# A change to a kernel

A Trainium2 kernel in raw Bass. Each change is traced through the code before it is run; then its result is given, and at the end why.

## The inputs

From the reference program:

~~~python
D_MODEL = 2048
BATCH = 1
SEQ = 256
DEPTH = 2
N_MEM = 256
EPS = 1e-6
SC_WIDTH = 1024
SC_KERNEL = 3
SSD_HEADS = 32
SSD_HEAD_DIM = 64
SSD_WIDTH = SSD_HEADS * SSD_HEAD_DIM
SSD_STATE = 128
SSD_GROUPS = 4
SSD_CONV = 4
SSD_CHUNK = 128
SSD_CONV_DIM = SSD_WIDTH + 2 * SSD_GROUPS * SSD_STATE
DT_MIN = 0.001
DT_MAX = 0.1
MLA_HEADS = 16
MLA_Q_RANK = 768
MLA_KV_RANK = 512
MLA_NOPE = 128
MLA_ROPE = 64
MLA_V = 128
MLA_WIDTH = MLA_HEADS * MLA_V
ROPE_THETA = 10000.0
Q_BLOCK = 128
MEM_HEADS = 4
MEM_HEAD_DIM = 128
MEM_WIDTH = MEM_HEADS * MEM_HEAD_DIM
EVEN_SPLITS = (SC_WIDTH, SC_WIDTH, SC_WIDTH, SC_WIDTH,
               SSD_WIDTH, SSD_CONV_DIM, SSD_HEADS, MEM_WIDTH, MEM_WIDTH)
EVEN_IN = sum(EVEN_SPLITS)
EVEN_OUT = SC_WIDTH + SSD_WIDTH + MEM_WIDTH
ODD_SPLITS = (MLA_Q_RANK, MLA_KV_RANK, MLA_ROPE, MLA_WIDTH, MEM_WIDTH, MEM_WIDTH)
ODD_IN = sum(ODD_SPLITS)
ODD_OUT = MLA_WIDTH + MEM_WIDTH
DEPTH_2 = 1
CHUNK = 64
N_MIXERS = 4
D_FF = 4 * D_MODEL
LRU_C = 8.0
def setup_inputs(seed=0):
    out = dict(first_inputs(seed))
    for name, value in second_inputs(seed + 1).items():
        if name != "x":
            out[name + "_2"] = value
    return out
def setup_inputs(seed=0):
    import zlib
    import numpy as np
    out = dict(_drawn_inputs(seed))
    spreads = {}
    factors = {'mem_norm_w': 8.0,
     'ssd_conv_b': 4.463,
     'norm1_w': 4.374,
     'mla_q_norm_w': 8.0,
     'mla_kv_norm_w': 6.811,
     'norm2_2': 3.304,
     'final_norm_2': 2.883,
     'ret_gn_gain_2': 5.112}
    for name, (base, spread) in spreads.items():
        noise = np.random.default_rng([zlib.crc32(name.encode()), seed]).standard_normal(out[name].shape)
        drawn = base * np.exp(spread * noise) if base else spread * noise
        out[name] = __import__('jax').numpy.asarray(drawn.astype(out[name].dtype))
    for name, factor in factors.items():
        out[name] = (out[name] * factor).astype(out[name].dtype)
    return out
~~~

## The kernel

This version passes the check below. Parts that the changes do not touch are left out, as marked.

~~~python
from contextlib import ExitStack
import numpy as np
import concourse.bass as bass
from concourse import mybir
P = 128
T = 256
D = 2048
EPS = 1e-6
AHEAD = 2
HALF = 8
F32 = mybir.dt.float32
F32R = mybir.dt.float32r
# ... lines 13 to 15 left out
AX = mybir.AxisListType
GROUPS = 4
MEM_SCALE = 128 ** -0.5
# ... lines 19 to 22 left out
PHASES = {
    "mem": ([16] * 8, 2),
    "gate": ([16] * 4, 8),
    "gate_out": ([16] * 4, 2),
    "ssd": ([16] * 12, 4),
# ... lines 28 to 31 left out
    "mla": ([6, 6, 6, 8, 8, 16, 8, 8], 8),
# ... lines 33 to 38 left out
for _b in range(FF_BLOCKS):
    PHASES[f"up{_b}"] = ([16] * 4, 4)
    PHASES[f"down{_b}"] = ([16] * 4, 4)
ORDER = list(PHASES)
PARTS = {
    "latent_q": [("latent", 1, j) for j in range(4)] + [("latent_tail", 0, j) for j in range(2)],
    "memq0": [("memq", 0, j) for j in range(4)],
    "latent_kv": [("latent", 0, j) for j in range(4)] + [("latent_tail", 0, 2)],
# ... lines 47 to 66 left out
class Count:
# ... lines 68 to 71 left out
    def slot(self, j, n):
        assert self.per % n == 0
        return (self.first + j) % n
    def half(self, j, h, lead=0):
# ... lines 76 to 79 left out
def build(nc, streams, w_dt, vecs, consts, mla_mask, ret_tab, ret_decay, pos, x, mem, out):
    ctx = ExitStack()
    with ctx:
        def sb(name, shape, dt=F32):
            return ctx.enter_context(nc.sbuf_tensor(name, shape, dt))
        def sem(name):
            return ctx.enter_context(nc.semaphore(name))
        NB = 2
        raw = sb("raw", [P, 4, 16, 128])
        w_hi = sb("w_hi", [P, 4, 8, 128], F32R)
        w_lo = sb("w_lo", [P, 4, 8, 128], F32R)
        hs = sb("hs", [P, 16, 2, T], F32R)
        ys = sb("ys", [P, 20, 2, T], F32R)
# ... lines 93 to 99 stand in the diff
        con = sb("con", [P, NCONST])
        GEN = 4610
        gen = sb("gen", [P, GEN])
        pj = ctx.enter_context(nc.psum_tensor("pj", [P, 2, 512], F32))
# ... lines 104 to 108 left out
        ident, ones, upto, after = (con[:, CONST[n][0]:CONST[n][1]] for n in ("ident", "ones", "upto", "after"))
# ... lines 110 to 124 left out
        outs_per = {f"down{b}": 2 for b in range(FF_BLOCKS)} | {"mem": 6, "ret_a": 10, "ret_b": 10} | {"gate_out": 8, "out0": 4, "out1": 4, "ret_out_a": 4, "ret_out_b": 4, "mla": 8}
# ... lines 126 to 134 left out
        def outputs(name, i=0):
            return Count(first_out[name], outs_per.get(name, len(SHAPES[name][0])) if SHAPES[name][1] > 1 else 0, i)
# ... lines 137 to 142 left out
        def part(name, i, j, h):
# ... lines 144 to 147 left out
            return c, j + AHEAD, 2 * c.slot(j + AHEAD, 2) + h, k if h else 0, max(n, k + 1) if h else min(n, k)
        def by_rows(name, j):
            return name.startswith("down") or (name in ("mem", "ret_a", "ret_b") and 4 <= j < 8)
        def weights(name, i, j, c, p, s, h, a, b):
            last = name.startswith("up") and isinstance(i, int) and i == SHAPES[name][1] - 1 and j >= len(SHAPES[name][0])
            if by_rows(name, j) or last:
                return [raw[:, c.slot(p, 4)].rearrange("p (t k) c -> p t (k c)", t=4)[:, :, 256 * h:256 * h + 256]] + [
                    w[:, s].rearrange("p (t k) c -> p t (k c)", t=4) for w in (w_hi, w_lo)]
            return raw[:, c.slot(p, 4), a:b, :], w_hi[:, s, 0:b - a, :], w_lo[:, s, 0:b - a, :]
        def cut(j, n):
            return n // 2 if j >= 2 and n <= HALF else HALF
        loaded = [sem(f"weights_loaded{s}") for s in range(4)]
        hi_ready = sem("weights_hi_ready")
# ... lines 161 to 167 stand in the diff
            keys_ready kv_spilled kv_free kv_loaded gate_tanh
            y_gate dt_split dt_raw dt_copied dt_logits dt_exp_in dt_exp dt_ready dte_logits dte_ready x_tile x_square
            x_spilled x_loaded acc_ready stat_ready var_ready rsqrt_ready h_hi h_ready conv_begun
# ... lines 171 to 181 left out
        S = {n: sem(n) for n in names}
        block = ctx.enter_context(nc.Block())
        total_panels = p0
        def run(engine, name, body, first=0):
            n = SHAPES[name][1]
            last = n - 1 if name == STEPS[-1] or name.startswith("up") else n
# ... lines 188 to 194 left out
        NORM = {"ssd": 0, "b_latent": 4, "q": 5, "kv": 6, "b_final": 7, "b_ret": 8, "ret_a": 9, "ret_b": 13, "b_mlp": 17}
        RES = ["gate_out", "out0", "out1", "ret_out_a", "ret_out_b"]
# ... lines 197 to 242 left out
        qn_, kn_, vt_, vrow_, zz_, zt_, qr, qro = carve(1024, [512] * 6 + [256] + [256])
# ... lines 244 to 259 left out
        def _(sp):
            def load(name, i, j, reused=True):
# ... lines 262 to 264 left out
                if reused:
                    sp.wait_ge(split_ready, c.half(j - 4, 1))
                if by_rows(name, j):
                    j0 = 0 if name.startswith("down") else 4
                    columns = streams[name][i, :, 2048 * j0:2048 * j0 + 8192].rearrange("p (t k) -> p t k", t=4)
                    sp.dma_start(raw[:, c.slot(j, 4)].rearrange("p (t k) c -> p t (k c)", t=4),
                                 columns[:, :, 512 * (j - j0):512 * (j - j0) + 512]).then_inc(loaded[c.slot(j, 4)], 16)
                    return
                sp.dma_start(raw[:, c.slot(j, 4), 0:size, :].rearrange("p t c -> p (t c)"),
                             streams[stream][turn, :, a:a + 128 * size]).then_inc(loaded[c.slot(j, 4)], 16)
            def mem_columns(c):
                sp.dma_start(mem_rows[:, :, 512 * c:512 * c + 512],
                             mem.rearrange("b (r p) c -> p (b r) c", p=P)[:, :, 512 * c:512 * c + 512]
                             ).then_inc(S[f"mem_rows{c}"], 16)
            for name in STEPS:
                count = len(SHAPES[name][0])
                if name == "mem":
# ... lines 282 to 302 left out
        def _(pool):
            pool.nop().then_inc(S["kv_free"], 1)
            def spill(i):
                pool.wait_ge(evacuated, outputs("mem", i)(5, 1 + NB))
# ... lines 307 to 309 left out
                pool.nop().then_inc(S["kv_free"], 1)
            run(pool, "mem", spill)
# ... lines 312 to 356 left out
            def mla_body(i):
                pool.wait_ge(evacuated, outputs("mla", i)(2, 1 + NB))
# ... lines 359 to 365 left out
            run(pool, "mla", mla_body, 1)
# ... lines 367 to 383 left out
        def _(act):
            A = nc.scalar.activation
            def split(name, i, j, h):
                it = part(name, i, j, h)
                if it:
                    c, p, s, a, b = it
                    act.wait_ge(loaded[c.slot(p, 4)], c.filled(p))
                    if h == 0 or (name in ("out0", "out1") and j % 2 == 0) or (name, j) == ("mla", 6) or (by_rows(name, j) and j != 7):
# ... lines 392 to 405 stand in the diff
                act.wait_ge(S["var_ready"], k)
                A(y, v, ACT.Ln)
                act.drain()
                A(y, y, ACT.Exp, scale=-0.5).then_inc(S["rsqrt_ready"], weight)
# ... lines 410 to 412 left out
            def row_square(k, src, r):
                junk = lat[:, 4 * r:4 * r + 4].rearrange("p a b c -> p (a b c)")
                A(junk, src[:, r], ACT.Square, accum_out=ss[:, 2 * k + r:2 * k + r + 1])
            def row_rsqrt(k, var, rsqrt_):
# ... lines 417 to 419 left out
                A(rs4[:, 2 * k:2 * k + 2], rs4[:, 2 * k:2 * k + 2], ACT.Exp, scale=-0.5).then_inc(S[rsqrt_], 1)
            def hi_columns(g, dst, w):
                act.wait_ge(S["transposed"], g + 1)
                for u in range(2):
                    c = 2 * g + u
                    A(dst[:, c, 0], mx[:, g % 6, T * u:T * (u + 1)], ACT.Copy, scale=V(w, c)).then_inc(S["part_hi"], 1)
            def first_split(s):
                if s % 2 == 0:
                    act.wait_ge(loaded[s // 2], 16)
                A(w_hi[:, s], raw[:, s // 2, HALF * (s % 2):HALF * (s % 2) + HALF], ACT.Copy).then_inc(hi_ready, 1)
# ... lines 430 to 433 left out
                    first_split(g // 4 * 2)
                    first_split(g // 4 * 2 + 1)
            def mem_body(i):
# ... lines 437 to 443 stand in the diff
                    split("mem", i, j, 1)
                    if i == 0 and j < 2:
# ... lines 446 to 457 left out
                    for c in H0.get((i, j), ()):
                        act.wait_ge(S["x_normed"], c + 1)
                        A(hs[:, c, 0], x_norm[:, c], ACT.Copy).then_inc(S["x_hi"], 1)
                    if i == 1 and j == 0:
                        act.dma_start(wdt[:], w_dt).then_inc(S["wdt_loaded"], 16)
                    if i == 1 and j == 4:
                        act.wait_ge(S["wdt_loaded"], 16)
                        A(wd[:, :, 0:32], wdt[:], ACT.Copy).then_inc(S["dt_split"], 1)
            for i in range(2):
                mem_body(i)
            def gate_body(i):
                for j in range(4):
                    if j == 1:
# ... lines 471 to 477 stand in the diff
            A(dtl[0:64], mx[0:64, 1], ACT.Copy).then_inc(S["dt_copied"], 1)
            def gate_out_body(i):
                for j in range(4):
                    if i == 1 and j == 2:
                        act.wait_ge(S["dte_logits"], 1)
# ... lines 483 to 496 stand in the diff
            def residual(name, ppo):
                gains, column_gain = NEXT.get(name, ([], None))
                def body(i):
                    for j in range(len(SHAPES[name][0])):
# ... lines 501 to 507 stand in the diff
                                act.wait_ge(S["x_tile"], i * 4 + (RES[name] + o + 1))
                            for k, gain in enumerate(gains):
                                ins = A(sq[k][o % 2], xT[:, i * 4 + o], ACT.Square, scale=dyn(gain, i, o))
                                if k == len(gains) - 1:
                                    ins.then_inc(S["x_square"], 1)
                            if column_gain:
                                A(hs[:, i * 4 + o, 0], xT[:, i * 4 + o], ACT.Copy,
                                  scale=dyn(column_gain, i, o)).then_inc(S["h_hi"], 1)
# ... lines 516 to 518 left out
            def mem_exp(c, heads, scores, probs, vh, values_):
                for u in range(heads):
                    A(vh[u].rearrange("p (m c) -> p m c", m=2), values_(u), ACT.Copy)
                    act.wait_ge(S["mem_shift"], c(u, 1))
                    for q in range(2):
                        A(probs[u][:, T * q:T * q + T], scores(u)[:, T * q:T * q + T], ACT.Exp, scale=MEM_SCALE,
                          bias=mstat[:, 4 * u + q:4 * u + q + 1], accum_out=mstat[:, 4 * u + 2 + q:4 * u + 3 + q])
                    act.drain().then_inc(S["mem_probs"], 1)
            def ssd_body(i):
                O = outputs("ssd", i)
                M = Count(0, 1, i)
                for j in range(12):
                    if j == 6:
                        act.wait_ge(S["cb_ready"], i * 1 + 1)
                        A(brow, mx[:, 0, 256:384], ACT.Copy).then_inc(S["brow_ready"], 1)
                        act.wait_ge(S["mem_pt"], M(0, 1))
                        A(pt_s, mx[:, 4], ACT.Copy).then_inc(S["mem_pt_copied"], 1)
                    if 2 <= j <= 7:
                        w = VEC["ssd_conv"][0] + 5 * (j - 2)
                        act.wait_ge(evacuated, O(j - 1, 1 + NB))
                        A(th[j % 2], cp[j % 2][:, 0:256], ACT.Identity, scale=vec[:, bass.ds(i * 30 + w, 1)],
                          bias=vec[:, bass.ds(i * 30 + (w + 4), 1)]).then_inc(S["conv_begun"], 1)
                    if 3 <= j <= 6:
# ... lines 542 to 544 left out
                        for h in range(4):
                            w = em[r][:, 128 * h:128 * h + 128]
                            A(w, w, ACT.Relu, scale=-1.0,
                              bias=cum[:, bass.ds(i * 8 + (32 * (r // 2) + 4 * (r % 2) + h), 1)])
                        act.drain()
                        A(em[r], em[r], ACT.Exp, scale=-1.0).then_inc(S["decay_ready"], 1)
# ... lines 551 to 556 left out
                    if j >= 8:
                        act.wait_ge(evacuated, O(j - 1, 1 + NB))
                        A(sz[:, j - 8], cp[j % 2][:, 3:259], ACT.Tanh, scale=0.5).then_inc(S["z_tanh"], 1)
                    if j == 10:
                        act.wait_ge(S["state_ready"], i * 1 + 1)
                        A(state, mx[:, 5], ACT.Copy).then_inc(S["state_copied"], 1)
# ... lines 563 to 567 left out
                    split("ssd", i, j, 0)
                    if 2 <= j <= 7:
                        act.wait_ge(S["conv_done"], i * 6 + (j - 1))
# ... lines 571 to 579 stand in the diff
                for n in range(4):
                    act.wait_ge(S["ssd_y"], i * 4 + n + 1)
                    A(ys[:, i * 4 + 4 + n, 0], xs[:, n], ACT.Copy).then_inc(S["y_ssd_hi"], 1)
            act.wait_ge(S["x_spilled"], 32)
            run(act, "ssd", ssd_body)
            residual("out0", 2)
            def lat_squares(k, dst, c, n):
                act.wait_ge(S["latent_ready"], k)
                A(dst, lraw[:, c:c + n], ACT.Square).then_inc(S["latent_squares"], 1)
            def lat_high(k, c, n):
                act.wait_ge(S["lat_scaled"], k)
                for t in range(c, c + n):
                    A(lat[:, t, 0], lraw[:, t], ACT.Copy, scale=V("kv_norm", t)).then_inc(S["lat_hi"], 1)
            def latent_q():
                for j in range(6):
                    if j == 2:
                        act.wait_ge(S["x_spilled"], 48)
                        lat_squares(1, qsq[0], 4, 2)
                    if j == 4:
                        lat_squares(2, qsq[1], 6, 2)
# ... lines 600 to 606 stand in the diff
                        A(sinT, ang, ACT.Sin)
                        A(cosT, ang, ACT.Sin, scale=0.5)
                        act.drain().then_inc(S["sin_ready"], 1)
            def latent_kv():
                for j in range(5):
                    if j == 4:
                        lat_squares(4, kvsq, 0, 4)
# ... lines 614 to 620 stand in the diff
                        lat_high(2, 6, 2)
                    if j == 2:
                        lat_high(3, 8, 2)
            def mem_turned(i):
                M = Count(4, 2, i)
                for u in range(2):
                    act.wait_ge(S["mem_pt"], M(u, 1))
                    A(pt_m[:, 512 * u:512 * u + 512], mx[:, turned_in[i][u]], ACT.Copy).then_inc(S["mem_pt_copied"], 1)
            def memq_body(i):
                name = f"memq{i}"
                M = Count(4, 2, i)
                for j in range(4):
                    split(name, 0, j, 0)
                    if j == 3:
                        for u in range(2):
                            act.wait_ge(S["mem_shift"], M(u, 1))
                            for q in range(2):
                                A(p_m[:, 512 * u + T * q:512 * u + T * q + T], mx[:, u, T * q:T * q + T], ACT.Exp,
                                  scale=MEM_SCALE, bias=mstat[:, 4 * u + q:4 * u + q + 1],
                                  accum_out=mstat[:, 4 * u + 2 + q:4 * u + 3 + q])
                            act.drain().then_inc(S["mem_probs"], 1)
# ... lines 642 to 648 stand in the diff
                    if i == 1 and j == 0:
                        rsqrt(NORM["kv"] + 1, lnv, lny)
                    if i == 1 and j == 2:
                        lat_high(4, 0, 4)
                act.wait_ge(evacuated, outputs(name)(3, 1 + NB))
                A(mt_m, mz_m, ACT.Tanh, scale=0.5).then_inc(S["mz_tanh"], 1)
            latent_q()
            act.wait_ge(S["kv_loaded"], 16)
            memq_body(0)
            latent_kv()
            memq_body(1)
            def mla_body(i, opening=False):
                O = outputs("mla", i)
                for j in range(8):
                    if opening and j == 6:
                        mem_turned(1)
                    if j == 6:
                        act.wait_ge(S["mla_shift"], i * 1 + 1)
                        for u in range(2):
                            for q, a, b in ((0, 0, 128), (1, 128, 384)):
                                k = 2 * u + q
                                e = s_[:, 384 * u + a:384 * u + b]
                                A(e, e, ACT.Exp, scale=MLA_SCALE, bias=pstat[:, k:k + 1],
# ... lines 672 to 694 stand in the diff
            mla_body(0, True)
            run(act, "mla", mla_body, 1)
            residual("out1", 2)
            def ret_body(name, first):
                def body(i, opening=False):
                    O = outputs(name, i)
                    for j in range(12):
                        if j == 9:
# ... lines 703 to 705 left out
                            A(kv[:, 0:1024], o_psum, ACT.Copy).then_inc(S["ret_o"], 1)
                        if j >= 9:
                            n = j - 9
                            act.wait_ge(evacuated, O(j - 3, 1 + NB))
                            A(th_r[:, T * (n % 2):T * (n % 2) + T], sg_r[:, n], ACT.Tanh,
                              scale=0.5).then_inc(S["ret_tanh"], 1)
                        if j == 10:
                            rsqrt(i * 1 + (NORM[name] + 1), vt_r[:, 0:256], vt_r[:, 256:512])
                        split(name, i, j, 0)
                        if j == 11:
# ... lines 716 to 722 stand in the diff
                        split(name, i, j, 1)
                        if opening and j == 0:
                            rsqrt(NORM["b_ret"] + 1, nv2, ny2, 2)
                    act.wait_ge(evacuated, O(9, 1 + NB))
                    A(th_r[:, T:2 * T], sg_r[:, 3], ACT.Tanh, scale=0.5).then_inc(S["ret_tanh"], 1)
# ... lines 728 to 733 left out
            def fin_part(i, r):
                return rows[:, r, bass.ds(i * 512, 512)]
            for b in range(FF_BLOCKS):
# ... lines 737 to 743 stand in the diff
                        if b == 0 and j in (1, 2):
                            act.wait_ge(S["rows_turned"], i * 2 + j)
                            A(fin_part(i, j - 1), mx[:, 1 + j], ACT.Copy).then_inc(S["rows_copied"], 1)
                def down_body(i):
                    name = f"down{b}"
                    for j in range(4):
                        split(name, i, j, 0)
                        if j == 3 and name == LAST and isinstance(i, int):
# ... lines 752 to 758 stand in the diff
                            act.wait_ge(S["fin_add"], i * 2 + r + 1)
                            A(fin_junk[r], fin_part(i, r), ACT.Square,
                              accum_out=fin_sum[:, bass.ds(i * 2 + r, 1)]).then_inc(S["fin_square"], 1)
                            if isinstance(i, int):
# ... lines 763 to 767 left out
                                A(fin[:, 4 + r:5 + r], fin[:, 4 + r:5 + r], ACT.Exp,
                                  scale=-0.5).then_inc(S["fin_rsqrt"], 1)
# ... lines 770 to 773 left out
                def fin_scale(r, n):
                    w = rows[:, r, 512 * n:512 * n + 512]
                    A(w, w, ACT.Copy, scale=fin[:, 2 + r:3 + r]).then_inc(S["fin_act"], 1)
                if b == 0:
                    up_body(0, True)
                run(act, f"up{b}", up_body, int(b == 0))
                run(act, f"down{b}", down_body)
        @block.vector
        def _(dve):
            v = nc.vector
            TT, TS, STT = v.tensor_tensor, v.tensor_scalar, v.scalar_tensor_tensor
            def split(name, i, j, h):
                it = part(name, i, j, h)
                if it:
                    c, p, s, a, b = it
                    dve.wait_ge(hi_ready, c.half(p, h))
                    w, hi, lo = weights(name, i, j + AHEAD, c, p, s, h, a, b)
# ... lines 791 to 803 stand in the diff
                dve.drain()
                v.tensor_copy(dst[0], src)
                dve.drain()
                return TT(dst[1], src, dst[0].bitcast(F32), ALU.subtract)
# ... lines 808 to 824 left out
            v.nop().then_inc(evacuated, NB)
# ... lines 826 to 836 left out
            def lo_columns(g, dst, w):
                for u in range(2):
                    c = 2 * g + u
                    dve.wait_ge(S["part_hi"], 2 * g + 2)
                    STT(out=dst[:, c, 1], in0=mx[:, g % 6, T * u:T * u + T], scalar=V(w, c),
                        in1=dst[:, c, 0].bitcast(F32), op0=ALU.mult, op1=ALU.subtract).then_inc(S["part_taken"], 1)
# ... lines 843 to 857 left out
            def mem_body(i):
                for j in range(8):
# ... lines 860 to 875 left out
                    split("mem", i, j, 0)
                    if j < 4:
                        evac("mem", i, j, keys[:, j])
# ... lines 879 to 882 left out
                    split("mem", i, j, 1)
# ... lines 884 to 904 left out
            def gate_body(i):
# ... lines 906 to 908 left out
                split("gate", i, 0, 0)
                evac("gate", i, 0, z_g)
                split("gate", i, 0, 1)
                split("gate", i, 1, 0)
                evac("gate", i, 1, c_g)
                split("gate", i, 1, 1)
                dve.wait_ge(S["gate_tanh"], i * 1 + 1)
                STT(out=s_g, in0=th_g, scalar=1.0, in1=z_g, op0=ALU.add, op1=ALU.mult)
                split("gate", i, 2, 0)
                evac("gate", i, 2, v_g)
                split("gate", i, 2, 1)
# ... lines 920 to 927 left out
                split("gate", i, 3, 0)
                evac("gate", i, 3, b_g)
                split("gate", i, 3, 1)
# ... lines 931 to 935 left out
            run(dve, "gate", gate_body)
# ... lines 937 to 1011 left out
            def gate_out_body(i):
                for j in range(4):
                    for u in range(2):
                        o = 2 * j + u
                        evac("gate_out", i, o, res[u])
# ... lines 1017 to 1019 left out
                        split("gate_out", i, j, u)
# ... lines 1021 to 1026 left out
            def softmax_shift(M, heads, scores):
                for u in range(heads):
                    dve.wait_ge(S["mem_scores"], M(u, 1))
                    v.reduce_max(mstat[:, 4 * u:4 * u + 2], scores(u).rearrange("p (q k) -> p q k", q=2), AX.X)
# ... lines 1031 to 1045 left out
            def ssd_body(i):
# ... lines 1047 to 1061 left out
                def silu(n):
                    dve.wait_ge(S["conv_tanh"], i * 6 + (n + 1))
                    dst = (bT, cT, xs[:, 0], xs[:, 1], xs[:, 2], xs[:, 3])[n]
# ... lines 1065 to 1191 left out
            def latent_q():
                for j in range(6):
                    split("latent_q", 0, j, 0)
                    if j == 0:
                        inverse_rms(NORM["b_latent"] + 1, 0, D, nv, ny, nt, rstd[:, 0:T])
                    evac("latent_q", 0, j, lraw[:, 4 + j], scale=rstd[:, 0:T], via=(krA, krB)[j % 2])
                    if j % 2:
                        dve.drain().then_inc(S["latent_ready"], 1)
                    split("latent_q", 0, j, 1)
# ... lines 1201 to 1218 left out
            def latent_kv():
                for j in range(5):
                    split("latent_kv", 0, j, 0)
# ... lines 1222 to 1233 left out
                    evac("latent_kv", 0, j, lraw[:, j] if j < 4 else krA, scale=rstd[:, 0:T])
                    if j == 3:
                        dve.drain().then_inc(S["latent_ready"], 1)
                    split("latent_kv", 0, j, 1)
# ... lines 1238 to 1265 left out
            def memq_body(i):
                name = f"memq{i}"
                M = Count(4, 2, i)
                for j in range(4):
# ... lines 1270 to 1288 left out
                    evac(name, 0, j, (mq_m, mz_m)[j // 2][:, T * (j % 2):T * (j % 2) + T], scale=rstd[:, 0:T])
# ... lines 1290 to 1297 left out
            latent_q()
            memq_body(0)
            latent_kv()
# ... lines 1301 to 1311 left out
            def mla_body(i, opening=False):
                for j in range(8):
                    if j == 5:
# ... lines 1315 to 1320 left out
                        v.reduce_max(pm[:, :, 0], s3[:, :, 0:128], AX.X)
                        v.reduce_max(pm[:, :, 1], s3[:, :, 128:384], AX.X)
# ... lines 1323 to 1334 left out
                    if j == 3:
                        evac("mla", i, 3, kn[0])
                    split("mla", i, j, 0)
# ... lines 1338 to 1341 left out
                    if j == 3:
                        evac("mla", i, 4, kn[1])
# ... lines 1344 to 1348 left out
                    elif j < 3:
                        evac("mla", i, j, (qn[0], qn[1], qr)[j])
                        if opening and j == 1:
                            lat_low(8, 2, 2)
                    elif j in (5, 7):
                        g = (j - 5) // 2
                        evac("mla", i, 6 + g, zz_[:, T * g:T * g + T], scale=rstd[:, 0:T])
                    split("mla", i, j, 1)
            mla_body(0, True)
            run(dve, "mla", mla_body, 1)
# ... lines 1359 to 1383 left out
            def ret_body(name, first):
                def body(i, opening=False):
# ... lines 1386 to 1389 left out
                    def rotate(src, dst):
# ... lines 1391 to 1397 left out
                        TT(dst[:, 0:256], t1, t2, ALU.subtract)
# ... lines 1399 to 1402 left out
                        return TT(dst[:, 256:512], t1, t2, ALU.add)
# ... lines 1404 to 1407 left out
                    def gate(n):
# ... lines 1409 to 1411 left out
                    for j in range(12):
# ... lines 1413 to 1416 left out
                            rotate(rq, k_r).then_inc(S["ret_qk"], 1)
                        if j == 6:
                            dve.wait_ge(S["ret_scores"], i * 1 + (first + 1))
# ... lines 1420 to 1426 stand in the diff
                                ins = TS(vrow_r[:, k], vrow_r[:, k], v_mean[:, k:k + 1], None, ALU.add)
                            ins.then_inc(S["ret_vcent"], 1)
                        if j >= 9:
                            gate(j - 9)
# ... lines 1431 to 1452 left out
                        if j >= 8:
                            evac(name, i, j - 2, sg_r[:, j - 8], scale=rstd[:, 0:T])
# ... lines 1455 to 1463 left out
                    gate(3)
# ... lines 1465 to 1473 left out
            for b in range(FF_BLOCKS):
                def up_body(i, opening=False):
                    for j in range(4):
                        split(f"up{b}", i, j, 0)
                        if opening and j == 0:
                            variance(NORM["b_mlp"] + 1, 0, D, up_v)
                        evac(f"up{b}", i, j, up_t[j % 2])
                        split(f"up{b}", i, j, 1)
# ... lines 1482 to 1492 left out
                def down_body(i):
                    name = f"down{b}"
                    O = outputs(name, i)
                    def add(r):
                        dve.wait_ge(output_ready, O(r, 1))
                        w = rows[:, r, bass.ds(i * 512, 512)]
                        TT(w, w, pj[:, O.slot(r, NB)], ALU.add).then_inc(evacuated, 1)
# ... lines 1500 to 1527 left out
                def fin_variance(r):
                    dve.wait_ge(S["fin_square"], 6 + r + 1)
                    v.reduce_sum(fin[:, r:r + 1], fin_sum.rearrange("p (i r) -> p r i", r=2)[:, r], AX.X)
# ... lines 1531 to 1547 left out
                run(dve, f"up{b}", up_body, int(b == 0))
# ... lines 1549 to 1552 left out
        def _(pe):
            mm = nc.tensor.matmul
            def panel(name, i, j, pieces, before={}, mid={}, late=()):
                c, O = panels(name, i), outputs(name, i)
                s = 2 * c.slot(j, 2)
                sizes = SHAPES[name][0]
                started = 2 if j and sizes[j - 1] <= cut(j - 1, sizes[j - 1]) or (name, j) == ("mla", 5) else 1
                half_ = cut(j, sizes[j])
                pe.wait_ge(split_ready, c.half(j, 0))
                for o, moving, at, opens, closes, weight in pieces:
                    k = O.slot(o, NB)
                    if opens:
                        pe.wait_ge(evacuated, O(o, 1))
                    order = [t for t in range(len(moving)) if t not in late] + list(late)
                    for h in (0, 1):
# ... lines 1568 to 1570 left out
                        for n in range(0, len(mine), 2):
                            for t in mine[n:n + 2]:
                                g = int(at + t >= half_)
                                u = at + t - g * half_
                                if g and u == 0:
                                    pe.wait_ge(split_ready, c.half(j, 1))
# ... lines 1577 to 1580 left out
                                ins = mm(pj[:, k], w_hi[:, s + g, u], moving[t], start=opens and t == 0, stop=False)
                                if u == 0 and not (g and late):
                                    ins.then_inc(half_started, 1 if g else started)
                            for t in mine[n:n + 2]:
                                g = int(at + t >= half_)
                                u = at + t - g * half_
                                ins = mm(pj[:, k, 0:T], w_lo[:, s + g, u], moving[t][:, 0], start=False,
# ... lines 1588 to 1590 left out
                    if closes:
                        ins.then_inc(output_ready, weight)
            def row_panel(name, i, j, src, out_, opens, closes, last=False):
                c, O = panels(name, i), outputs(name, i)
                s = 2 * c.slot(j, 2)
# ... lines 1596 to 1599 left out
                pe.wait_ge(split_ready, c.half(j, 0))
                for n, (r, u) in enumerate(order):
                    if n == (2 if opens or last else 4):
                        pe.wait_ge(split_ready, c.half(j, 1))
                    if opens and u == 0:
                        pe.wait_ge(evacuated, O(out_ + r, 1))
                    bank = pj[:, O.slot(out_ + r, NB)]
# ... lines 1607 to 1613 left out
                    if closes and u == 3:
                        ins.then_inc(output_ready, 1)
# ... lines 1616 to 1621 left out
            def transpose_to(dst, src):
                return nc.tensor.transpose(dst, src, ident)
# ... lines 1624 to 1646 left out
            def first_panel():
                c, O = panels("mem", 0), outputs("mem", 0)
                s, k = 2 * c.slot(0, 2), O.slot(0, NB)
                for g in range(6):
                    columns(g)
                pe.wait_ge(evacuated, O(0, 1))
                for g in range(8):
                    if g % 4 == 0:
                        pe.wait_ge(split_ready, c.half(0, g // 4))
# ... lines 1656 to 1664 left out
                ins.then_inc(output_ready, 1)
# ... lines 1666 to 1704 left out
            def sums():
# ... lines 1706 to 1729 left out
            def two_panels(name, src, cut_, wait):
                c, O = panels(name, 0), outputs(name, 0)
                def some(j, a, b):
                    s, k = 2 * c.slot(j, 2), O.slot(j, NB)
                    for t in range(a, b):
                        h, u = t // HALF, t % HALF
                        if u == 0:
                            pe.wait_ge(split_ready, c.half(j, h))
# ... lines 1738 to 1743 left out
                    if b == 16:
                        ins.then_inc(output_ready, 1)
                for j in range(2):
                    pe.wait_ge(evacuated, O(j, 1))
# ... lines 1748 to 1776 left out
            def ssd_body(i):
                O = outputs("ssd", i)
# ... lines 1779 to 1787 left out
                def scores():
                    pe.wait_ge(evacuated, O(0, 1 + NB))
# ... lines 1790 to 1840 left out
            def mem_values(i):
                M = Count(4, 2, i)
                for u in range(2):
                    pe.wait_ge(S["mem_pt_copied"], M(1 if i else u, 1))
                    dst = mx[:, 2, T * u:T * u + T] if i else mx[:, 4 + u, 0:T]
# ... lines 1846 to 1850 left out
            def memq_body(i, inside):
                def scores():
                    pe.wait_ge(evacuated, outputs(f"memq{i}")(1, 1 + NB))
# ... lines 1854 to 1875 left out
            def mla_body(i, opening=False):
                O = outputs("mla", i)
                kv_t, q_t, h_t = tiles(lat, 0, 4), tiles(lat, 4, 10), tiles(hs, 0, 16)
                def scores():
                    pe.wait_ge(S["qk_ready"], i * 1 + 1)
                    for u, kr_ in enumerate((krA, krB)):
                        for q, a, n in ((0, 0, 128), (1, 128, 256)):
                            dst = mx[:, u, a:a + n]
# ... lines 1884 to 1892 left out
                def values_panel():
                    c = panels("mla", i)
                    s, bank = 2 * c.slot(4, 2), pj[:, O.slot(5, NB)]
                    pe.wait_ge(split_ready, c.half(4, 1))
                    pe.wait_ge(evacuated, O(5, 1))
                    for r in range(2):
                        for t in range(4):
                            dst = bank[:, T * r:T * r + T]
# ... lines 1901 to 1906 left out
                    ins.then_inc(output_ready, 1)
# ... lines 1908 to 1931 left out
            def ret_body(name, first):
                def body(i, opening=False):
# ... lines 1934 to 1936 left out
                    def pv():
                        pe.wait_ge(S["ret_vcent"], i * 1 + (first + 1))
                        pe.wait_ge(S["decay_used"], i * 1 + (first + 1))
                        for n in range(4):
                            dst = mx[:, 3 + n // 2, T * (n % 2):T * (n % 2) + T]
# ... lines 1942 to 1970 left out
            def up_panel(name, i, j):
                c, O = panels(name, i), outputs(name, i)
                s, k = 2 * c.slot(j, 2), O.slot(j, NB)
                pe.wait_ge(split_ready, c.half(j, 0))
                pe.wait_ge(evacuated, O(j, 1))
                order = [4 * t + 2 * h + u for h in range(2) for t in range(4) for u in range(2)]
                for n, t in enumerate(order):
                    h, u = n // 8, n % 8
                    if n == 8:
                        pe.wait_ge(split_ready, c.half(j, 1))
# ... lines 1981 to 1984 left out
                ins.then_inc(output_ready, 1)
# ... lines 1986 to 2018 left out
def _stream(name, inp):
# ... lines 2020 to 2024 left out
    up, down = inp["mlp_w_up_2"][0], inp["mlp_w_down_2"][0]
# ... lines 2026 to 2077 left out
def _vectors(inp):
# ... lines 2079 to 2088 left out
    gate = inp["sc_conv_w"]
# ... lines 2090 to 2138 left out
~~~

## The check

Each version is built for the chip and then run in the instruction-level simulator with its race detector on. The run must end, and the outputs must be finite and agree with the reference within bounds. A version can fail by a data race, a semaphore race, a deadlock, NaN or inf, wrong values, a read of memory that it has not written, or a refusal by the build. The simulator fills memory that was never written with NaN and refuses most reads of bytes that still belong to an earlier tile. The race detector takes semaphore waits and drains, with what follows from them, as order. Queue order serves between TensorE's matmuls and transposes, except in the row-tile case below; on another engine it does not order a compute instruction's write after an earlier compute instruction's read, whatever the distance. It also counts as data races, when nothing orders them, two engines on one PSUM bank and 32-partition quadrant, reads included; two matmuls from different row tiles of one tiling mode into one bank and quadrant; and two Pool instructions in which different Q7 cores both read or both write the same 16 partitions, the cores being counted from each operand's start partition. A wait on an engine's compute instruction covers its earlier compute instructions. Most reads of SBUF or PSUM bytes last written under another tensor's name are refused, padding included.

## Change 1, to the kernel above

~~~diff
--- before.py
+++ after.py
@@ -93,7 +93,6 @@
         lat = sb("lat", [P, 10, 2, T], F32R)
         xT = sb("xT", [P, 16, T])
         kv = sb("kv", [P, 2048])
-        half = sb("half", [P, NB, T])
         wdt = sb("wdt", [P, 16, 32])
         small = sb("small", [P, 224])
         vec = sb("vec", [P, NVEC])
@@ -161,7 +160,6 @@
         split_ready = sem("weights_split_ready")
         half_started = sem("half_started")
         output_ready = sem("output_ready")
-        half_copied = sem("half_copied")
         evacuated = sem("evacuated")
         names = """mem_rows0 mem_rows1 mem_rows2 mem_rows3 x_rows con_loaded vec_loaded wdt_loaded mem_squares mem_var mem_rsqrt mem_diag mem_row
             x_squares x_var x_rsqrt x_diag x_row transposed part_hi part_taken x_turned x_copied x_normed x_hi h0_ready
@@ -392,14 +390,13 @@
                         act.wait_ge(half_started, c.half(p - 2, h, 1))
                     w, hi, lo = weights(name, i, j + AHEAD, c, p, s, h, a, b)
                     A(hi, w, ACT.Copy).then_inc(hi_ready, 1)
-            def copy_half(name, i, o, weight=1):
+            def panel_done(name, i, o):
                 c = outputs(name, i)
                 act.wait_ge(output_ready, c(o, 1))
-                A(half[:, c.slot(o, NB)], pj[:, c.slot(o, NB), 0:T], ACT.Copy).then_inc(half_copied, weight)
             def rows_out(name, i, r, dst, scale=1.0, sums=None):
                 O = outputs(name, i)
                 act.wait_ge(output_ready, O(4 + r, 1))
-                A(dst, pj[:, O.slot(4 + r, NB)], ACT.Copy, scale=scale, accum_out=sums).then_inc(half_copied, 1)
+                A(dst, pj[:, O.slot(4 + r, NB)], ACT.Copy, scale=scale, accum_out=sums)
                 act.drain().then_inc(evacuated, 1)
             def rsqrt(k, v, y, weight=1):
                 nc.scalar.preload_act_table_set(LOG_EXP)
@@ -437,7 +434,7 @@
                 for j in range(8):
                     split("mem", i, j, 0)
                     if j < 4:
-                        copy_half("mem", i, j)
+                        panel_done("mem", i, j)
                     if j == 7:
                         for r in range(2):
                             rows_out("mem", i, r, values[:, r], rs4[:, r:r + 1])
@@ -471,7 +468,7 @@
                         act.wait_ge(evacuated, outputs("gate", i)(0, 1 + NB))
                         A(th_g, z_g, ACT.Tanh, scale=0.5).then_inc(S["gate_tanh"], 1)
                     split("gate", i, j, 0)
-                    copy_half("gate", i, j)
+                    panel_done("gate", i, j)
                     split("gate", i, j, 1)
             run(act, "gate", gate_body)
             act.wait_ge(S["dt_raw"], 1)
@@ -483,14 +480,14 @@
                         A(cum_out, mx[0:64, 2, 0:128], ACT.Copy).then_inc(S["cum_ready"], 1)
                         A(cum, mx[:, 1, 64:128], ACT.Copy)
                         A(dte, mx[:, 1, 0:32], ACT.Exp).then_inc(S["dte_ready"], 1)
-                    copy_half("gate_out", i, 2 * j)
+                    panel_done("gate_out", i, 2 * j)
                     split("gate_out", i, j, 0)
                     if i == 0 and j == 1:
                         act.wait_ge(S["dt_exp_in"], 1)
                         A(dtw[2], dtw[1], ACT.Exp)
                         A(ea, vec[:, VEC["a_log"][0]:VEC["a_log"][1]], ACT.Exp)
                         act.drain().then_inc(S["dt_exp"], 1)
-                    copy_half("gate_out", i, 2 * j + 1)
+                    panel_done("gate_out", i, 2 * j + 1)
                     split("gate_out", i, j, 1)
             gate_out_body(0)
             gate_out_body(1)
@@ -501,7 +498,7 @@
                         split(name, i, j, 0)
                         if j % ppo == ppo - 1:
                             o = j // ppo
-                            copy_half(name, i, o)
+                            panel_done(name, i, o)
                         split(name, i, j, 1)
                         if j % ppo == ppo - 1:
                             if gains:
@@ -571,9 +568,10 @@
                         A(th[j % 2], cv[j % 2], ACT.Tanh).then_inc(S["conv_tanh"], 1)
                     if j == 11:
                         rsqrt(i * 1 + 1, r0[:, 0:256], r0[:, 256:512])
-                    copy_half("ssd", i, j)
                     if j == 11:
                         nc.scalar.preload_act_table_set(EXP_TANH)
+                    panel_done("ssd", i, j)
+                    if j == 11:
                         act.wait_ge(evacuated, O(11, 1 + NB))
                         A(th0, cv0, ACT.Tanh, scale=0.5).then_inc(S["mz_tanh"], 1)
                     split("ssd", i, j, 1)
@@ -600,7 +598,7 @@
                     split("latent_q", 0, j, 0)
                     if j == 0:
                         rsqrt(NORM["b_latent"] + 1, nv, ny)
-                    copy_half("latent_q", 0, j)
+                    panel_done("latent_q", 0, j)
                     split("latent_q", 0, j, 1)
                     if j == 2:
                         act.wait_ge(S["angle_ready"], 1)
@@ -614,7 +612,7 @@
                     split("latent_kv", 0, j, 0)
                     if j == 1:
                         mem_turned(0)
-                    copy_half("latent_kv", 0, j)
+                    panel_done("latent_kv", 0, j)
                     split("latent_kv", 0, j, 1)
                     if j == 1:
                         lat_high(1, 4, 2)
@@ -642,7 +640,7 @@
                     if i == 0 and j == 0:
                         act.wait_ge(S["latent_sums"], 1)
                         lat_squares(3, qsq[1], 8, 2)
-                    copy_half(name, 0, j)
+                    panel_done(name, 0, j)
                     split(name, 0, j, 1)
                     if i == 0 and j == 2:
                         rsqrt(NORM["q"] + 1, lnv, lny)
@@ -672,23 +670,23 @@
                                   accum_out=pstat[:, 4 + k:5 + k])
                         act.drain().then_inc(S["mla_probs"], 1)
                     if j == 3:
-                        copy_half("mla", i, 3)
+                        panel_done("mla", i, 3)
                     split("mla", i, j, 0)
                     if j == 3:
-                        copy_half("mla", i, 4)
+                        panel_done("mla", i, 4)
                     if j < 3:
-                        copy_half("mla", i, j)
+                        panel_done("mla", i, j)
                     if j == 4:
                         act.wait_ge(output_ready, O(5, 1))
-                        A(vrow_, pj[:, O.slot(5, NB)], ACT.Copy).then_inc(half_copied, 1)
+                        A(vrow_, pj[:, O.slot(5, NB)], ACT.Copy)
                         act.drain().then_inc(evacuated, 1)
                     if j == 5:
-                        copy_half("mla", i, 6)
+                        panel_done("mla", i, 6)
                     if j == 7:
                         act.wait_ge(S["mla_pt"], i * 1 + 1)
                         A(pt_.rearrange("p (u c) -> p u c", u=2), mx[:, 3:5, 0:384],
                           ACT.Copy).then_inc(S["mla_pt_copied"], 1)
-                        copy_half("mla", i, 7)
+                        panel_done("mla", i, 7)
                     split("mla", i, j, 1)
                 act.wait_ge(evacuated, O(7, 1 + NB))
                 A(zt_, zz_, ACT.Tanh, scale=0.5).then_inc(S["mla_tanh"], 1)
@@ -716,7 +714,7 @@
                             act.wait_ge(S["ret_gated"], i * 1 + (first + 1))
                             A(ys[:, bass.ds(i * 4, 3)][:, :, 0], o_r[:, 0:3], ACT.Copy).then_inc(S["ret_hi"], 1)
                         if j < 4 or j >= 8:
-                            copy_half(name, i, j if j < 4 else j - 2)
+                            panel_done(name, i, j if j < 4 else j - 2)
                         if j == 7:
                             for r in range(2):
                                 rows_out(name, i, r, vrow_r[:, r], rstd[:, 256 + r:257 + r], v_sum[:, r:r + 1])
@@ -737,7 +735,7 @@
                 def up_body(i, opening=False):
                     for j in range(4):
                         split(f"up{b}", i, j, 0)
-                        copy_half(f"up{b}", i, j)
+                        panel_done(f"up{b}", i, j)
                         split(f"up{b}", i, j, 1)
                         if opening and j == 0:
                             rsqrt(NORM["b_mlp"] + 1, up_v, up_y)
@@ -752,7 +750,6 @@
                             break
                         if j == 3:
                             act.wait_ge(output_ready, outputs(name, i)(1, 1))
-                            act.nop().then_inc(half_copied, 2)
                         split(name, i, j, 1)
                     if name == LAST:
                         for r in range(2):
@@ -791,13 +788,13 @@
                     TT(lo, w, hi.bitcast(F32), ALU.subtract).then_inc(split_ready, 1)
             def evac(name, i, o, dst, weight=1, scale=None, via=None):
                 c = outputs(name, i)
-                dve.wait_ge(half_copied, c(o, 1))
+                dve.wait_ge(output_ready, c(o, 1))
                 k = c.slot(o, NB)
                 if scale is None:
-                    TT(dst, pj[:, k, T:2 * T], half[:, k], ALU.add).then_inc(evacuated, weight)
+                    v.reduce_sum(dst, pj[:, k].rearrange("p (q t) -> p t q", q=2), AX.X).then_inc(evacuated, weight)
                 else:
                     via = dst if via is None else via
-                    TT(via, pj[:, k, T:2 * T], half[:, k], ALU.add)
+                    v.reduce_sum(via, pj[:, k].rearrange("p (q t) -> p t q", q=2), AX.X)
                     dve.drain()
                     TT(dst, via, scale, ALU.mult).then_inc(evacuated, weight)
             def hi_lo(dst, src):
@@ -1420,7 +1417,7 @@
                             dve.wait_ge(S["decay_loaded"], i * 16 + 16 * (first + 1))
                             TT(sd, mx[:, 0, 0:384], dec, ALU.mult).then_inc(S["decay_used"], 1)
                         if j == 8:
-                            dve.wait_ge(half_copied, outputs(name, i)(5, 1))
+                            dve.wait_ge(evacuated, outputs(name, i)(5, 1 + NB))
                             TS(v_mean, v_sum, -1.0 / 512, None, ALU.mult)
                             dve.drain()
                             for k in range(2):
~~~

### Trace

1. Hunks in order.
- `half` (SBUF, 2 KiB per partition) and semaphore `half_copied` are removed.
- `copy_half` becomes `panel_done`: a ScalarE wait on `output_ready` with no instruction behind it. `rows_out` keeps its copy and its `evacuated` drain.
- Call sites in mem, gate, gate_out, residual, ssd, latent, memq, mla, ret and up are renamed. In ssd the table preload moves ahead of the wait. In mla the `vrow_` copy loses its increment.
- down loses `act.nop().then_inc(half_copied, 2)`.
- `evac` waits on `output_ready` and issues `v.reduce_sum` over both halves of PSUM bank `pj[:, k]`.
- ret j == 8 waits on `evacuated` at `(5, 1 + NB)`.

2. Operand of the new reduce. `pj[:, k]` is [128, 512] fp32, one 2 KiB bank. `"p (q t) -> p t q", q=2` gives [128, 256, 2] with steps 1 and 256 elements. Reducing X leaves [128, 256], the shape the old add wrote. Element t is `pj[t] + pj[256+t]`, the old sum. Partitions stay in dim 0. The instruction has one PSUM tensor input, within the Trainium skill's PSUM limit for VectorE; its read needs only element alignment. The destinations whose declarations are printed are fp32, and named carved ones such as `zz_` come from the fp32 scratch. Both halves are written: `mm(pj[:, k], w_hi...)` covers 512 columns and `w_lo` adds into 0:T. Legality and arithmetic close.

3. Can `evac` read too early? It waits `output_ready` at `c(o, 1)`, the same count `copy_half` used on ScalarE. The closing matmul carries `ins.then_inc(output_ready, weight)`. PE returns to the bank after `pe.wait_ge(evacuated, O(o, 1))`. With `v.nop().then_inc(evacuated, NB)`, output 2 waits for 3 = 2 + 1, so output 0 has been drained. ScalarE no longer reads that bank in these outputs. No bank conflict arises.

4. `evacuated` has two incrementing engines. Formerly VectorE's increment for output o came after ScalarE's earlier ones through `half_copied`. Can a VectorE increment now stand in for a missing ScalarE one? In mem i=0, ScalarE drains outputs 4 and 5 at j=7. Output 6 is mem i=1, j=0; PE opens it at `evacuated` >= 7, needing output 4 only. Its weights were split at j=6, so PE could finish it while ScalarE still copies output 5.
   VectorE, however, runs `split("mem", i, 7, 1)` before the next turn. That waits `dve.wait_ge(hi_ready, c.half(p, h))`, and ScalarE issues that hi copy after both `rows_out` drains. The wait covers them, so increment 6 follows increment 5. Closed by the j=7, h=1 split.

5. Same question in ret. ScalarE drains 4 and 5 at j=7 before `split(name, i, j, 1)`; VectorE evacuates output 6 at j=8, beyond that half's `hi_ready`. In mla, ScalarE drains output 5 at j=4 ahead of its second split; VectorE evacuates output 6 at j=5, after splits (4,1) and (5,0). Both close.
   The opposite direction is a VectorE increment before a ScalarE one. In mem and ret both row outputs open at panel 4, so opening output 5 needs output 3 evacuated before output 4 closes. For mla outputs 4 and 5, the deleted edge ran from ScalarE to VectorE and `copy_half` never waited for VectorE's evacuation of 4. That relation is not weakened by this edit, although lines 1908-1931, which may order it, are left out.

6. ret j == 8. The old wait covered the copy that produces `vrow_r` and `v_sum`. The new value means outputs 0 to 5 evacuated. Outputs 0-3 are VectorE's, 4 and 5 come from `act.drain().then_inc(evacuated, 1)`, and output 6 cannot have been counted: VectorE evacuates it later in the same iteration. ScalarE's drain follows the `accum_out` copy, so data and sum are complete. ScalarE's path there needs nothing VectorE does after the wait: its `rows_out` waits only on PE, whose row panels have their splits from j <= 5. No cycle.

7. Lost coverage: `half_copied` also ordered all ScalarE work before `copy_half` ahead of VectorE work after `evac`. The usual order on both engines is split h=0, output, split h=1, so only ScalarE work between split h=0 and the output loses cover.
- ssd 2..7: `A(th[j % 2], cv[j % 2], ACT.Tanh)` increments `conv_tanh`; `silu` waits on it.
- ssd reads of `cp[j % 2]` precede split (j,0). The next evacuation into that buffer is a panel later, after further splits' `hi_ready`.
- ssd j=11: `rsqrt` increments `rsqrt_ready`.
- latent_q j=0: `inverse_rms` is ahead of `evac` and needs the inverse root; `rsqrt` signals `rsqrt_ready`.
- memq j=3: probabilities signal `mem_probs`. memq0 j=0: squares signal `latent_squares`.
- mla j=7: `pt_` signals `mla_pt_copied`. ret j=11: hi copies signal `ret_hi`; `evac` writes `sg_r[:, 3]`, not `o_r`.

8. Places where `evac` comes before a split: gate_out and mla output 3. In gate_out i=1, j=2, ScalarE's `cum` and `dte` work precedes output 4; VectorE's write goes to `res[0]`, which that work does not touch. The exponentials carry `dte_ready`, and `dtw` ends in a drain with `dt_exp`. At mla j=3, ScalarE has nothing after split (2,1) before output 3, and PE's old reads of `kn[0]` are earlier in PE order than the matmul signalling output 3. Closed.

9. VectorE rewriting its own operands: could the ScalarE detour have been the order? `up_t[j % 2]` is rewritten two outputs later; the intervening panel's processing is in 1482-1492, left out. The printed `hi_lo` helper drains, but its use there is not visible. Scaled evacuations have a printed `dve.drain()` between reduce and multiply. `res[u]` is in the same position, with 1017-1019 and 1021-1026 left out. ScalarE's `copy_half` itself waited only on PE; order that came through other ScalarE waits the interleaved `hi_ready` waits still pass on at each split. No printed line shows a lost edge.

10. down: removing the nop leaves later waits sound, since they now use `output_ready`, and `add(r)` already did. The ScalarE wait for output 1 remains. Every printed `half_copied` wait has been replaced, so no orphan wait can hang. ScalarE waits in `panel_done` keep the old conditions; moving the preload ahead of one adds no dependency.

11. Weighing. No certain fault is found. The riskiest new access is VectorE's evacuation of output 6 right after ScalarE's row outputs, where two engines feed `evacuated`; `dve.wait_ge(hi_ready, c.half(p, h))` in the second split of j=7 closes it. Residual doubt lies in left-out same-engine reuse and carved buffers. A pass is forecast.

Verdict before the run: it passes the check (chance of passing: 86 in 100).

### Result

The version passed the check. It also gave the right result on a Trainium2 chip.

## Why change 1 passed

A near version failed with a data race:

~~~text
RaceCondition: Single-core race (core 0)
WRITE(w_hi) without proper synchronization with prior op READ(w_hi) which is PE instruction #51, but this WRITE is only synchronized with PE instructions through #49.
Prior Instruction I-8365 :  PE Matmult out=[dt.float32@pj_set:[[1024, 128], [1, 512]]] in=[dt.float32r@ys_set+4608:[[10240, 128], [1, 512]], dt.float32r@w_hi_set+1152:[[4096, 128], [1, 128]]] start_tensor_calc=False stop_tensor_calc=False tile_size=(128, 128) tile_position=(0, 0) 
[cut]
~~~

From that version to this one (the hunks that bear on the fault; 11 others are left out):

~~~diff
--- before.py
+++ after.py
@@ -391,4 +391,7 @@
                     w, hi, lo = weights(name, i, j + AHEAD, c, p, s, h, a, b)
                     A(hi, w, ACT.Copy).then_inc(hi_ready, 1)
+            def panel_done(name, i, o):
+                c = outputs(name, i)
+                act.wait_ge(output_ready, c(o, 1))
             def rows_out(name, i, r, dst, scale=1.0, sums=None):
                 O = outputs(name, i)
@@ -481,4 +488,5 @@
                         A(ea, vec[:, VEC["a_log"][0]:VEC["a_log"][1]], ACT.Exp)
                         act.drain().then_inc(S["dt_exp"], 1)
+                    panel_done("gate_out", i, 2 * j + 1)
                     split("gate_out", i, j, 1)
             gate_out_body(0)
@@ -491,4 +499,5 @@
                         if j % ppo == ppo - 1:
                             o = j // ppo
+                            panel_done(name, i, o)
                         split(name, i, j, 1)
                         if j % ppo == ppo - 1:
~~~

The copy could be deleted, but its wait could not. `split(name, i, j, 1)` writes panel j+2's second half into the `w_hi` slot that panel j's second half still occupies. The printed `half_started` wait is conditional (`h == 0` and a few named cases), so an ordinary second half gets its release from `act.wait_ge(output_ready, c(o, 1))`. This is now `panel_done`, placed before that split. The closing matmul increments `output_ready`, so the wait covers PE's earlier reads of both halves.

The near version lacks `panel_done` and its calls. Its message names a PE matmul reading `w_hi_set+1152`: 1152 = 1024 + 128, slot 1, tile 1, a second half. The moving operand `ys_set+4608` is 4608 / 512 = tile 9. The unordered writer is likely ScalarE's `A(hi, w, ACT.Copy)`, synchronized only through PE #49, while the read is #51. The message does not name the phase. The deciding rule is the message's: the write must be synchronized with that read.

The reduction holds too: `"p (q t) -> p t q"` adds elements t and 256+t of one bank, after the same `output_ready` count.

The trace in hindsight. The forecast was right. Steps 2, 3 and 10 carried it: operand, bank order, and "ScalarE waits in `panel_done` keep the old conditions". The main gap is that no step says what those waits protect, the second-half `w_hi` slot; step 11 ranked the shared `evacuated` count as riskiest instead. That count recounts correctly: output 6 opens at 7, which is 2 + 5. Steps 5 and 9 leaned partly on left-out lines (PE order in mla, same-engine reuse of `up_t` and `res`). The pass settles those doubts for the checker; the correct chip result shows only that run.

To carry over. When a copy is removed from one engine, check whether the wait in front of it also releases a buffer that the same engine overwrites next, here the second-half weight slot. Keep that wait unless another one covers the last reader.
